# A change to a kernel

A Trainium2 kernel in raw Bass. Each change is traced through the code before it is run; then its result is given, and at the end why.

## The inputs

From the reference program:

~~~python
D_MODEL = 1024
BATCH = 1
SEQ = 512
DEPTH = 2
GRID_W = 64
CTX_LEN = 256
Q_BLOCK = 128
WINDOW = 128
ROPE_BASE = 10000.0
EPS = 1e-6
NEG_INF = -1e30
MLA_HEADS = 8
MLA_NOPE = 64
MLA_ROPE = 32
MLA_V = 64
MLA_Q_RANK = 256
MLA_KV_RANK = 256
GQA_HEADS = 8
GQA_KV_HEADS = 2
GQA_DIM = 64
WIN_HEADS = 8
WIN_KV_HEADS = 2
WIN_DIM = 64
CONV_CH = 512
CONV_K = 3
AB_MIX = MLA_HEADS * MLA_V + GQA_HEADS * GQA_DIM
AB_SPLIT = (MLA_Q_RANK, MLA_KV_RANK, MLA_ROPE,
            GQA_HEADS * GQA_DIM, GQA_KV_HEADS * GQA_DIM, GQA_KV_HEADS * GQA_DIM,
            AB_MIX)
AB_IN = sum(AB_SPLIT)
CD_MIX = WIN_HEADS * WIN_DIM + CONV_CH
CD_SPLIT = (WIN_HEADS * WIN_DIM, WIN_KV_HEADS * WIN_DIM, WIN_KV_HEADS * WIN_DIM,
            CONV_CH, CONV_CH, CONV_CH, CD_MIX)
CD_IN = sum(CD_SPLIT)
PLE_DIM = 256
HEAD_DIM = 128
MIX_WIDTH = D_MODEL
N_HEADS_A = MIX_WIDTH // (2 * HEAD_DIM)
A_QK_DIM = HEAD_DIM // 2
A_V_DIM = HEAD_DIM
N_HEADS_B = MIX_WIDTH // (2 * HEAD_DIM)
QBLK = 128
def setup_inputs(seed=0):
    out = dict(first_inputs(seed))
    for name, value in second_inputs(seed + 1).items():
        if name != "x":
            out[name + "_2"] = value
    return out
def setup_inputs(seed=0):
    import zlib
    import numpy as np
    out = dict(_drawn_inputs(seed))
    spreads = {}
    factors = {'mla_cq_gain': 8.0,
     'mla_ckv_gain': 3.149,
     'mla_q_gain': 8.0,
     'mla_k_gain': 8.0,
     'gqa_q_gain': 8.0,
     'gqa_k_gain': 8.0,
     'win_q_gain': 8.0,
     'win_k_gain': 8.0,
     'win_sink': 8.0,
     'norm_g_2': 5.91,
     'b_forget_2': 8.0,
     'qn_a_2': 8.0,
     'kn_a_2': 8.0,
     'qn_b_2': 8.0,
     'kn_b_2': 8.0,
     'lam_q1_2': 8.0,
     'lam_k1_2': 8.0,
     'lam_q2_2': 2.894,
     'subln_g_2': 8.0,
     'qn_c_2': 8.0,
     'kn_c_2': 8.0}
    for name, (base, spread) in spreads.items():
        noise = np.random.default_rng([zlib.crc32(name.encode()), seed]).standard_normal(out[name].shape)
        drawn = base * np.exp(spread * noise) if base else spread * noise
        out[name] = jnp.asarray(drawn.astype(out[name].dtype))
    for name, factor in factors.items():
        out[name] = (out[name] * factor).astype(out[name].dtype)
    return out
~~~

## The kernel

This version passes the check below. Parts that the changes do not touch are left out, as marked.

~~~python
import math
from contextlib import ExitStack
import numpy as np
import concourse.bass as bass
from concourse import mybir
F32 = mybir.dt.float32
F32R = mybir.dt.float32r
I32 = mybir.dt.int32
ACT = mybir.ActivationFunctionType
ALU = mybir.AluOpType
AX = mybir.AxisListType
P = 128
D = 1024
KT = D // P
NX, NC = 4, 2
NT = NX + NC
# ... lines 17 to 19 left out
CW = 512
# ... lines 21 to 26 left out
def shape_constants():
# ... lines 28 to 43 left out
    for name, half in (("grid64", 16), ("grid32", 8)):
        inv = (np.float32(10000.0) ** (-np.arange(half, dtype=np.float32) / np.float32(half))).astype(np.float32)
        ang = np.stack([row[:, None] * inv, col[:, None] * inv], 1).astype(np.float32)
        both = np.stack([np.cos(ang.astype(np.float64)), np.sin(ang.astype(np.float64))])
        both = both.reshape(2, NX, P, 2, half).transpose(2, 0, 1, 3, 4)
        out[name] = np.ascontiguousarray(both.reshape(P, -1)).astype(np.float32)
# ... lines 50 to 58 left out
class Plan:
    def __init__(self):
        self.chunks, self.units, self.splits = [], [], 0
    def chunk(self, name, w, tiles, lhs, evac, split=True, form="row", kts=KT, slabs=2):
# ... lines 63 to 71 left out
def build(nc, io, out, known):
# ... lines 73 to 85 left out
    def at(name, key):
        if known is None:
            return sem(name), 1
        return sem(name), known[name, key]
    with ctx:
        def sb(name, shape, dt=F32):
            return ctx.enter_context(nc.sbuf_tensor(name, shape, dt))
        def same_place(*tensors):
            sizes, made = [], []
            for group in tensors:
                inner = ExitStack()
                made.append([inner.enter_context(nc.sbuf_tensor(n, s, d)) for n, s, d in group])
                inner.close()
                sizes.append(sum(4 * math.prod(s[1:]) for _, s, _ in group))
            ctx.enter_context(nc.sbuf_tensor(tensors[0][0][0] + "_place", [P, max(sizes) // 4], F32))
            return [t for group in made for t in group]
# ... lines 102 to 109 left out
        gain_c = sb("gain_c", [P, 2, KT])
# ... lines 111 to 117 left out
        silu_pad = sb("silu_pad", [P, KT, 32])
# ... lines 119 to 124 left out
        nlam = sb("nlam", [P, 1])
        ssq = sb("ssq", [P, 96])
        rstd = sb("rstd", [P, 64])
        heads_rstd = sb("heads_rstd", [P, 96])
        row_ssq = sb("row_ssq", [P, 2, 8])
        row_rstd = sb("row_rstd", [P, 8])
# ... lines 131 to 137 stand in the diff
        fcum = sb("fcum", [P, NX, 4])
        fparts = sb("fparts", [P, NX, 4, 2], F32R)
        ang, turns, mod_row = same_place([("ang", [P, NX, 24], F32), ("turns", [P, NX, 24], F32)], [("mod_row", [P, P], F32)])
        rx = sb("rx", [P, NT, D])
        rz = sb("rz", [P, NT, D])
        gate = sb("gate", [P, 2, D])
# ... lines 144 to 150 stand in the diff
             ("k_twice", [P, NT, 2 * P], F32)],
# ... lines 152 to 158 stand in the diff
        qTh, kTh, pr1, prT1, qT2, kT2, pr2, prT2, fk, every, qTs, kTs, mod_w_even, whi_third, wlo_third = same_place(
            [("qTh", [P, 2, NT * P], F32R), ("kTh", [P, 2, NT * P], F32R)] + [(n_, [P, 2, NT * P], F32) for n_ in ("pr1", "prT1")],
            [(n_, [P, 2, NX * P], F32) for n_ in ("qT2", "kT2", "pr2", "prT2")] + [("fk", [P, 2, CW], F32R), ("every", [P, P], F32R)],
            [(n_, [P, 2, NT * P], F32R) for n_ in ("qTs", "kTs")],
            [("mod_w_even", [P, KT, CW], F32)],
            [("whi_third", [P, 2, CW], F32R), ("wlo_third", [P, 2, CW], F32R)])
        cq, gq, kr, buf0, buf1, buf2, pTh, pTl, mod_w_odd = same_place(
            [("cq", [P, NT, CW], F32), ("gq", [P, NT, 768], F32), ("kr", [P, NT, 32], F32)],
            [("buf0", [P, NX, CW], F32), ("buf1", [P, NX, CW], F32), ("buf2", [P, NX, CW], F32)],
            [("pTh", [P, 2, CW], F32R), ("pTl", [P, 2, CW], F32R)],
            [("mod_w_odd", [P, KT, CW], F32)])
        mla_k = rx[:, :, :].rearrange("p t n -> p (t n)")[:, 0:NT * 768].rearrange("p (t n) -> p t n", t=NT)
        buf3 = rx[:, NX:NT, :].rearrange("p a b -> p (a b)").rearrange("p (t n) -> p t n", t=NX)
        buf6 = rz[:, NX:NT, :].rearrange("p a b -> p (a b)").rearrange("p (t n) -> p t n", t=NX)
        colb, colc = buf6, buf3
        colh = cq[:, :, :].rearrange("p t n -> p (t n)")[:, 0:NX * CW].rearrange("p (c n) -> p c n", c=NX)
        colz = rz[:, 0:NX, CW:D]
        psum = ctx.enter_context(nc.psum_tensor("psum", [P, 8, 512], F32))
# ... lines 177 to 205 left out
        def stage(name, items):
            ST[name] = [plan.chunk(f"{name}{i}" if len(items) < 10 else f"{name}_{i}", *it[0], **it[1]) for i, it in enumerate(items)]
        def mod_stage(name, parts):
            stage(name, [((io["mod_w"][i][:, m * P:(m + 1) * P], [0], "silu_c", ("dve", "mod")),
                          dict(split=False, slabs=KT)) for i, m in parts])
# ... lines 211 to 243 left out
        following = {"up": "gqa", "in2": "win", "in3": "diff", "in4": "odd"}
# ... lines 245 to 276 left out
        lhs_of = {"hT": (hTh, hTl, 0), "h2": (h2h, h2l, 0), "cT0": (cTh, cTl, 0), "cT2": (cTh, cTl, 2), "pT": (pTh, pTl, 0)}
# ... lines 278 to 285 left out
        turn = {
            "h1": dict(rows=of_rz, slabs=KT, groups=X6, dst=(hTh, hTl, 0), affine=lambda k, t: modulation_of(0, k, t)),
            "c": dict(rows=lambda t, k: cq[:, t, k * P:(k + 1) * P], slabs=4, groups=X6, dst=(cTh, cTl, 0)),
            "m1": dict(rows=of_rz, slabs=KT, groups=X6, dst=(hTh, hTl, 0)),
            "h2": dict(rows=of_rz, slabs=KT, groups=X6, dst=(hTh, hTl, 0), affine=lambda k, t: modulation_of(1, k, t)),
            "m2": dict(rows=of_rz, slabs=4, groups=X4, dst=(hTh, hTl, 0)),
            "h3": dict(rows=of_rx, slabs=KT, groups=X4, dst=(h2h, h2l, 0), gain=0),
            "m3": dict(rows=of_rz, slabs=KT, groups=X4, dst=(h2h, h2l, 0)),
            "g3": dict(rows=of_rx, slabs=KT, groups=X4, dst=(h2h, h2l, 0)),
            "p3": dict(rows=lambda t, k: buf2[:, t, k * P:(k + 1) * P], slabs=2, groups=X4, dst=(pTh, pTl, 0)),
            "h4": dict(rows=of_rx, slabs=KT, groups=X4, dst=(h2h, h2l, 0), gain=1),
            "m4": dict(rows=of_rz, slabs=KT, groups=X4, dst=(h2h, h2l, 0)),
            "g4": dict(rows=of_rx, slabs=KT, groups=X4, dst=(h2h, h2l, 0)),
# ... lines 299 to 329 left out
        late_turns = {"mla": "m1", "win": "m2", "fox": "m3", "odd": "m4"}
# ... lines 331 to 354 left out
        def units_of(name):
            if name in ("gqa", "mla"):
                return [(h, t) for h in range(8) for t in (0, 4, 1, 5, 2, 3)]
            if name == "diff":
                return [(h, t) for h in range(4) for t in ((3, 0, 2, 1) if h < 3 else (3, 2, 1, 0))]
            return [(h, t) for h in range(4 if name == "fox" else 8) for t in ((3, 0, 2, 1) if name != "win" else XT)]
# ... lines 361 to 367 stand in the diff
        def score_bank(j):
            return 2 * (j % 2)
        def blocks_of(name, t):
            if name in ("gqa", "mla"):
                return ALL if t < NX else CT
            if name == "win":
                return CT + [b for b in (t - 1, t, t + 1) if 0 <= b < NX]
            return list(range(t + 1))
        def bias_of(name, t):
# ... lines 377 to 379 left out
            if name in ("diff", "fox"):
# ... lines 381 to 384 left out
        DK = dict(gqa=64, mla=96, win=64, diff=128, fox=128, odd=128)
        DV = dict(gqa=64, mla=64, win=64, diff=128, fox=128, odd=128)
        SCALE = dict(gqa=64 ** -0.5, mla=96 ** -0.5, win=64 ** -0.5, diff=64 ** -0.5, fox=128 ** -0.5, odd=128 ** -0.5)
        GROUP = dict(gqa=4, mla=1, win=4, diff=1, fox=1, odd=1)
# ... lines 389 to 391 left out
        def q_rows(name, h):
            if name == "gqa":
                return lambda t: gq[:, t, 256 + h * 64:256 + (h + 1) * 64]
            if name == "mla":
                return lambda t: mla_q[:, t, h * 96:(h + 1) * 96]
            if name == "win":
                return lambda t: gq[:, t, 256 + h * 64:256 + (h + 1) * 64]
            if name == "diff":
                return lambda t: buf0[:, t, h * P:(h + 1) * P]
            if name == "fox":
                return lambda t: buf3[:, t, h * P:(h + 1) * P]
            return half(buf0, buf1, h)
        def keys_twice(name):
            return k_twice[:, :, :] if name == "gqa" else k_beside[:, 0:NT, CW:CW + 2 * P]
        def k_rows(name, g):
# ... lines 407 to 410 left out
            if name == "diff":
                return lambda t: buf1[:, t, g * P:(g + 1) * P]
            if name == "fox":
                return lambda t: buf4[:, t, g * P:(g + 1) * P]
            return half(buf2, buf3, g)
        def v_rows(name, h, b):
            if name in ("gqa", "win"):
                return gq[:, b, 128 + (h // 4) * 64:128 + (h // 4 + 1) * 64]
            if name == "mla":
                return cq[:, b, h * 64:(h + 1) * 64]
            if name == "diff":
                return buf2[:, b, h * P:(h + 1) * P]
            if name == "fox":
                return buf5[:, b, h * P:(h + 1) * P]
            return half(buf4, buf5, h)(b)
        STACKED, PARTED = ("gqa", "win"), ("mla",)
        ROUNDED = STACKED + PARTED
        def temps(name):
            if name in STACKED:
                return qTs, kTs, pr1, prT1
            return (qTh, kTh, pr1, prT1) if name in PARTED else (qT2, kT2, pr2, prT2)
        def pair_preps(n_):
            if n_ < 0:
                return []
            name, j = PAIR[n_]
            out_ = [(name, p_) for p_ in prep_times(name).get(j, [])]
            if 12 <= n_ < 15:
# ... lines 438 to 451 stand in the diff
            if name == "gqa":
                return kTg[:, part, a:b]
            if name == "win":
                return kTw[:, a // P:b // P, CW + part * P:CW + (part + 1) * P]
            return temps(name)[1][0:DK[name], g % 2, a:b]
        def shaped(ap, like):
            return ap.rearrange("p (n d) -> p n d", d=P) if len(like.shape) == 3 else ap
        def preps_of(name):
            out_, d = [], (P if name in STACKED else DK[name])
            qT, kT, _, _ = temps(name)
            per = len(units_of(name)) // (len(set(h for h, _ in units_of(name))))
            wide = name in ("gqa", "mla")
            heads = sorted(set(h for h, _ in units_of(name)))
            for h in heads:
                need = next(j for j, (a, _) in enumerate(units_of(name)) if a == h)
# ... lines 467 to 474 left out
                if name == "fox":
                    out_.append((("fk", h, 0), need, (lambda h_: lambda t: f32(fparts[:, t, h_, :]))(h), XT, fk[0:2, h % 2, :], 2))
            return out_
        def prep_times(name):
            at_, preps = {}, preps_of(name)
            nxt = 0
            for p_ in preps:
# ... lines 482 to 485 left out
                heads = [h for h, _ in units_of(name)]
# ... lines 487 to 494 left out
        def parts_of(name, p_):
            key, _, _, tiles, dst, d = p_
            if name in PARTED:
                lo = (qTl if key[0] == "q" else kTl)[0:d, key[1] % 2, tiles[0] * P:(tiles[-1] + 1) * P]
# ... lines 499 to 504 left out
        def copied(name, p_):
            if name in ROUNDED:
                return ("heads_lo", (name, p_[0]))
            if name == "fox":
                return ("heads_copied", (name, p_[0]))
            return ("heads_copied_v" if p_[0] in [q_[0] for q_ in prep_times(name)[-1]] else "heads_copied", (name, p_[0]))
        BEFORE = {"gqa": {("up", 2): (0, 2), ("up", 3): (2, 4)}, "win": {("in2", 5): (0, 2), ("in2", 6): (2, 3)},
                  "diff": {("in3", 7): (0, 1), ("in3", 8): (1, 2)}, "odd": {("in4", 6): (0, 1), ("in4", 7): (1, 2)}}
        LEADS = {("mla", 40): ("out1", 0), ("mla", 43): ("out1", 1), ("win", 2): ("out2", 0), ("win", 3): ("out2", 1),
                 ("fox", 2): ("out3", 0), ("fox", 3): ("out3", 1), ("odd", 2): ("out4", 0), ("odd", 3): ("out4", 1)}
# ... lines 515 to 526 left out
        def prep_bank(name, p_):
            first = [q_[0] for q_ in prep_times(name)[-1]]
            if p_[0] not in first or name == "fox":
# ... lines 530 to 536 left out
        norms = {
# ... lines 538 to 541 left out
            "mq": (lambda t: heads_view(mla_q[:, t, :], 8), 8, 96, "mla_q_gain", ALL, "grid32"),
# ... lines 543 to 555 left out
        def rope_parts(kind, view, t):
            if kind == "grid64":
                v = view.rearrange("p h (b s x) -> p h b s x", b=2, s=2)
                c_, s_ = grid64[:, 0, t], grid64[:, 1, t]
            elif kind == "grid32":
                v = view[:, :, 64:96].rearrange("p h (b s x) -> p h b s x", b=2, s=2)
                c_, s_ = grid32[:, 0, t], grid32[:, 1, t]
            else:
# ... lines 564 to 566 left out
                c_ = cos2[:, t, a:a + half_].unsqueeze(1)
# ... lines 568 to 622 left out
        def _(eng):
# ... lines 624 to 704 left out
            eng.wait_ge(*at("product_v", ("fox", len(units_of("fox")) - 1)))
# ... lines 706 to 721 left out
        def _(eng):
            reader = {}
            def bank_free(b):
                if b in reader:
                    eng.wait_ge(*at(*reader[b]))
            def turn_group(name, k, g):
# ... lines 728 to 731 left out
                for n_, t in enumerate(g):
                    mm = eng.transpose(psum[:, b, n_ * P:(n_ + 1) * P], turn[name]["rows"](t, k), ident[:, :])
                mm.then_inc(*to("turned", (name, k, g[0])))
                reader[b] = ("turn_lo", (name, k, g[0]))
            def product(c, operand_ready, groups_beside):
                hi, lo, slab0 = lhs_of[c["lhs"]]
                w = c["width"]
                for i, u in enumerate(c["units"]):
# ... lines 740 to 743 left out
                    for n_, t in enumerate(c["tiles"]):
# ... lines 745 to 748 left out
                        for k in range(2):
                            slab = slab0 + u["k0"] + k
                            first, last_ = i == 0 and k == 0, end and k == 1
# ... lines 752 to 761 left out
                            mm = eng.matmul(dst, a[1], ww[0], start=False, stop=last_)
                        if end:
                            reader[b] = evac_of(c["name"], t)
                            mm.then_inc(*to("product", (c["name"], t)))
                        elif n_ == n_tiles - 1:
                            mm.then_inc(*to("product", ("unit", u["id"])))
# ... lines 768 to 792 left out
            def first_modulation(p):
                b = 4 if p < 2 else 7
                bank_free(b)
                for k in range(KT):
                    if k % 4 == 0:
                        eng.wait_ge(*at(f"load_m{p}{k // 4}", 1))
                    for m in range(4):
                        mm = eng.matmul(psum[32 * m:32 * m + 32, b, 0:P], silu_pad[:, k, :], mod_w(p)[:, k, m * P:(m + 1) * P],
                                        start=k == 0, stop=k == KT - 1)
                mm.then_inc(*to("first_mod", p))
# ... lines 803 to 821 left out
            def modulation_unit(c):
# ... lines 823 to 826 left out
                for k in range(KT):
                    q = 32 * (k % 4)
                    mm = eng.matmul(psum[q:q + 32, b, 0:P], silu_pad[:, k, :], w_[:, k, :], start=k < 4, stop=k >= 4)
                mm.then_inc(*to("unit_used", u["id"]))
# ... lines 831 to 837 left out
            def spread_gate(i, s, j):
                eng.wait_ge(*at("evac_dve", (last_of_mod[i]["name"], 0)))
                bank_free(7)
                for k in range(4):
                    col = modc[:, i, 16 + 4 * j + k, s:s + 1].broadcast_to([P, P])
                    mm = eng.matmul(psum[:, 7, k * P:(k + 1) * P], col, ident[:, :], start=True, stop=True)
                mm.then_inc(*to("spread", (i, s, j)))
                reader[7] = ("spread_copied", (i, s, j))
            def keep_clock(n_):
                bank_free(6)
                for _ in range(n_):
                    mm = eng.transpose(psum[:, 6, 0:P], ident[:, :], ident[:, :])
                kept[0] += 1
                mm.then_inc(*to("clock_kept", kept[0]))
            kept = [0]
            def running_sums():
# ... lines 854 to 858 left out
                mm = eng.matmul(psum[:, 7, 16:32], ones, gates, start=True, stop=True)
                mm.then_inc(*to("cumsum", 0))
# ... lines 861 to 869 left out
            def prep(name, p_):
                key, _, rows, tiles, _, d = p_
# ... lines 872 to 879 left out
                for n_, t in enumerate(tiles):
                    mm = eng.transpose(psum[0:m_, b, n_ * P:(n_ + 1) * P], rows(t), ident[:, :])
                mm.then_inc(*to("heads_turned", (name, key)))
                reader[b] = copied(name, p_)
            def attention(name):
# ... lines 885 to 893 left out
                for j in range(n_units + lag + 1):
                    if j < n_units:
# ... lines 896 to 920 left out
                        for a, b, c0 in spans:
                            dst = psum_flat[:, s0 * 512 + c0:s0 * 512 + c0 + b - a]
                            if name in STACKED:
                                eng.matmul(shaped(dst, ks(a, b)), q_, ks(a, b), start=True, stop=False)
                                mm = eng.matmul(shaped(dst, kl(a, b)), q_, kl(a, b), start=False, stop=True)
                            elif name in PARTED:
                                eng.matmul(dst, q_, ks(a, b), start=True, stop=False)
                                eng.matmul(dst, q_, kTl[0:dk, h % 2, a:b], start=False, stop=False)
                                mm = eng.matmul(dst, qTl[0:dk, h % 2, t * P:(t + 1) * P], ks(a, b), start=False, stop=True)
                            else:
                                mm = eng.matmul(dst, q_, ks(a, b), start=True, stop=True)
                        mm.then_inc(*to("scores", (name, j)))
# ... lines 933 to 939 left out
                    if lag <= j < n_units + lag:
# ... lines 941 to 944 left out
                        for b0, b1, bk in ((0, nb0, 4), (nb0, nb, 5)):
                            if b0 >= nb:
                                continue
                            bank_free(bk)
                            for b in range(b0, b1):
                                mm = eng.transpose(psum[:, bk, (b - b0) * P:(b - b0 + 1) * P], pr[:, i % 2, b * P:(b + 1) * P], ident[:, :])
                            mm.then_inc(*to("probs_turned", (name, i, int(b0 > 0))))
                            reader[bk] = ("probs_a" if b0 == 0 else "probs_b", (name, i))
                    if lag < j:
# ... lines 954 to 959 left out
                        bank_free(6)
                        for n_, b in enumerate(bl):
                            mm = eng.matmul(psum[:, 6, 0:dv], prT[:, i % 2, n_ * P:(n_ + 1) * P], v_rows(name, h, b),
                                            start=n_ == 0, stop=n_ == len(bl) - 1)
                        mm.then_inc(*to("product_v", (name, i)))
                        reader[6] = ("mixed", (name, i))
# ... lines 966 to 974 left out
            def pair_attention():
                for name in ("diff", "fox"):
# ... lines 977 to 980 left out
                for n_ in range(len(PAIR) + BEHIND_SCORES + 1):
                    if n_ < len(PAIR):
# ... lines 983 to 988 left out
                        if name == "diff":
                            for m in range(2):
                                part = slice(64 * m, 64 * m + 64)
                                bank_free(s0 + m)
                                eng.matmul(psum[:, s0 + m, 0:w], qT2[part, h % 2, cols], kT2[part, h % 2, 0:w], start=True, stop=True)\
                                   .then_inc(*to("scores", (name, j, m)))
                                reader[s0 + m] = ("exps", (name, j, m))
                        else:
                            bank_free(s0)
# ... lines 998 to 1000 left out
                            reader[s0] = ("exps", (name, j, 0))
# ... lines 1002 to 1006 left out
                        if n_ == 6:
                            running_sums()
                    i = n_ - BEHIND_SCORES
                    if 0 <= i < len(PAIR):
                        name, j, h, t, w = pair_size(i)
                        eng.wait_ge(*at(*(("joined", j) if name == "diff" else ("exps", (name, j, 0)))))
                        bank_free(4 + i % 2)
                        for b in range(t + 1):
                            mm = eng.transpose(psum[:, 4 + i % 2, b * P:(b + 1) * P], pair_probs(i, 0, b * P, (b + 1) * P), ident[:, :])
                        mm.then_inc(*to("probs_turned", (name, j)))
                        reader[4 + i % 2] = ("probs_act", (name, j))
                    i = n_ - BEHIND_SCORES - 1
# ... lines 1019 to 1029 stand in the diff
            eng.transpose(psum[:, 7, 0:16], silu_tmp, ident[0:16, 0:16]).then_inc(*to("c_turned", 0))
            reader[6], reader[7] = ("mod_b_copied", 0), ("c_copied", 0)
            eng.wait_ge(*at("c_copied", 0))
            first_modulation(0)
            turn_first(0)
            for group in groups_of("h1", 0, 2, XT):
                turn_group("h1", *group)
# ... lines 1037 to 1041 left out
            reader[1] = ("vector", ("row_rstd", "2"))
# ... lines 1043 to 1056 left out
        def _(eng):
            def split_hi(u):
# ... lines 1059 to 1063 left out
                eng.activation(hi_of(u)[:, :, 0:w], wraw[:, u["id"] % RAW, :, 0:w], ACT.Copy).then_inc(*to("split_hi", u["id"]))
            def pieces(kind, t):
                def z(c0, c1, at_=0):
                    return (c0, c1, rz[:, t, at_:at_ + c1 - c0], ACT.Silu)
                def copy(dst, c0=0):
                    return (c0, c0 + dst.shape[-1], dst, ACT.Copy)
                return {
# ... lines 1071 to 1074 left out
                    "mq0": lambda: [copy(mla_q[:, t, 0:384])], "mq1": lambda: [copy(mla_q[:, t, 384:768])],
# ... lines 1076 to 1080 left out
                    "qb": lambda: [copy(buf3[:, t, :])], "kb": lambda: [copy(buf4[:, t, :])],
                    (2560, 2946): lambda: [copy(buf5[:, t, 0:386])],
                    (2946, 3332): lambda: [copy(buf5[:, t, 386:512]), copy(flog[:, t, :], 126), z(130, 386)],
                    (3332, 3716): lambda: [z(0, 384, 256)], (3716, 4100): lambda: [z(0, 384, 640)],
                    "q0": lambda: [copy(buf0[:, t, :])], "q1": lambda: [copy(buf1[:, t, :])], "k0": lambda: [copy(buf2[:, t, :])],
                    "k1": lambda: [copy(buf3[:, t, :])], "v0": lambda: [copy(buf4[:, t, :])], "v1": lambda: [copy(buf5[:, t, :])],
                    "sig0": lambda: [(0, 512, rz[:, t, 0:512], ACT.Sigmoid)], "sig1": lambda: [(0, 512, rz[:, t, 512:1024], ACT.Sigmoid)],
                }[kind]()
            def evacuate(c, t, n_):
                b, w, kind = c["banks"][n_], c["width"], c["evac"][1]
                eng.wait_ge(*at("product", (c["name"], t)))
                src, scale = psum[:, b, 0:w], 1.0
                if c["name"][:3] in ("in3", "in4"):
                    scale = row_rstd[:, t:t + 1]
                    eng.wait_ge(*at("vector", ("row_rstd", c["name"][2])))
                if kind in ("mkv0", "mkv1"):
                    h0 = 4 * (kind == "mkv1")
                    both = src.rearrange("p (h d) -> p h d", h=4)
                    eng.activation(mla_k[:, t, :].rearrange("p (h d) -> p h d", h=8)[:, h0:h0 + 4, 0:64], both[:, :, 0:64], ACT.Copy)\
                       .then_inc(*to("mla_keys", (t, h0)))
                    eng.activation(cq[:, t, h0 * 64:(h0 + 4) * 64].rearrange("p (h d) -> p h d", h=4), both[:, :, 64:128], ACT.Copy)\
# ... lines 1102 to 1104 left out
                for n2, (a, b2, dst, fn) in enumerate(parts):
                    key = (c["name"], t) if n2 == len(parts) - 1 else (c["name"], t, n2)
                    eng.activation(dst, src[:, a:b2], fn, scale=scale).then_inc(*to("evac_act", key))
# ... lines 1108 to 1110 left out
            def turn_hi(name, k0, k1, tiles=None):
                tr = turn[name]
                hi, _, s0 = tr["dst"]
                for k, g in groups_of(name, k0, k1, tiles):
# ... lines 1115 to 1119 left out
                    scale = gain_c[:, tr["gain"], k:k + 1] if "gain" in tr else 1.0
# ... lines 1121 to 1152 left out
            def prep(name, p_):
                key, _, _, tiles, dst, d = p_
                if name not in ROUNDED and name != "fox" and p_[0] in [q_[0] for q_ in prep_times(name)[-1]]:
# ... lines 1156 to 1158 left out
                eng.activation(out_, shaped(psum[0:out_.shape[0], prep_bank(name, p_), 0:len(tiles) * P], out_), ACT.Copy)\
                   .then_inc(*to("heads_copied", (name, key)))
            def square_rows(tag, tiles, halves=(0, 1)):
                for j in halves:
                    for t in tiles:
                        for w_ in rows_ready[tag](t, j):
                            eng.wait_ge(*at(*w_))
                        eng.activation(rz[:, t, j * CW:(j + 1) * CW], rx[:, t, j * CW:(j + 1) * CW], ACT.Square,
                                       accum_out=row_ssq[:, j, t:t + 1]).then_inc(*to("row_squares", (tag, j, t)))
            def attention(name):
# ... lines 1169 to 1171 left out
                for j in range(len(units) + lag):
# ... lines 1173 to 1178 left out
                    if j < len(units):
# ... lines 1180 to 1182 left out
                        if j >= 2:
                            t2 = units[j - 2][1]
                            last_half = ("probs_turned", (name, j - 2, int(len(blocks_of(name, t2)) > first_blocks(name, t2))))
                            eng.wait_ge(*at(*last_half))
                        if name == "win":
                            eng.activation(psum_flat[:, s0 * 512 + w:s0 * 512 + w + 1], nsink[:, h:h + 1], ACT.Copy)\
# ... lines 1189 to 1191 left out
                        eng.activation(pr[:, j % 2, 0:w], psum_flat[:, s0 * 512:s0 * 512 + w], ACT.Exp,
                                       bias=nmax[:, j % 4:j % 4 + 1], scale=-1.0,
                                       accum_out=rsum[:, j % 4:j % 4 + 1]).then_inc(*to("exps", (name, j)))
                    if j >= lag:
# ... lines 1196 to 1198 left out
                        if nb > nb0:
                            eng.wait_ge(*at("probs_turned", (name, i, 1)))
                            if i >= 2:
                                eng.wait_ge(*at("product_v", (name, i - 2)))
                            eng.activation(prT[:, i % 2, nb0 * P:nb * P], psum[:, 5, 0:(nb - nb0) * P], ACT.Copy)\
# ... lines 1204 to 1213 left out
                    if name == "win" and r == 5 and 0 <= c < NX:
                        eng.wait_ge(*at("convolved", c))
                        eng.activation(hTh[:, 4 + c, 0:CW], colb[:, c, :], ACT.Copy).then_inc(*to("conv_hi", c))
            def pair_attention():
                for n_ in range(len(PAIR) + BEHIND_SCORES + 1):
                    if n_ < len(PAIR):
                        for what in pair_preps(n_):
                            prep(*what)
# ... lines 1222 to 1229 stand in the diff
                            eng.activation(pair_probs(n_, m, 0, w), psum[:, score_bank(n_) + m, 0:w], ACT.Exp, bias=nmax[:, c_:c_ + 1], scale=-1.0,
                                           accum_out=rsum[:, c_:c_ + 1]).then_inc(*to("exps", (name, j, m)))
                        if (name, j) in LEADS:
                            lead, k = LEADS[name, j]
                            split_hi(ahead_of(lead)[k])
                    i = n_ - BEHIND_SCORES
                    if 0 <= i < len(PAIR):
                        name, j, h, t, w = pair_size(i)
                        eng.wait_ge(*at("probs_turned", (name, j)))
                        if i >= 2:
                            eng.wait_ge(*at("product_v", PAIR[i - 2]))
                        eng.activation(prT2[:, i % 2, 0:w], psum[:, 4 + i % 2, 0:w], ACT.Copy).then_inc(*to("probs_act", (name, j)))
                    i = n_ - BEHIND_SCORES - 1
# ... lines 1243 to 1249 stand in the diff
                if n_ >= 1:
                    eng.wait_ge(*at("mod_turned", order_of_mod[n_ - 1]["name"]))
                eng.wait_ge(*at("unit_used", c["units"][-1]["id"]))
                eng.activation(mod_row[:, :], psum[:, c["banks"][0], 0:P], ACT.Copy).then_inc(*to("mod_rows", c["name"]))
            def spread(i, s_, j):
                if (i, j) == (1, 0):
# ... lines 1256 to 1258 left out
                eng.activation(gate[:, s_, j * CW:(j + 1) * CW], psum[:, 7, :], ACT.Copy).then_inc(*to("spread_copied", (i, s_, j)))
# ... lines 1260 to 1262 left out
            eng.activation(mod_b[:, :, :].rearrange("p i k -> p (i k)"), psum[:, 6, 0:48], ACT.Copy).then_inc(*to("mod_b_copied", 0))
            eng.wait_ge(*at("silu_zero", 0))
            eng.wait_ge(*at("c_turned", 0))
            eng.activation(silu_pad[:, :, 0:2], psum[:, 7, 0:16].rearrange("p (s k) -> p k s", s=2), ACT.Copy).then_inc(*to("c_copied", 0))
            def first_rows(p):
                eng.wait_ge(*at("first_mod", p))
                eng.activation(gate[:, 0, p * P:(p + 1) * P], psum[:, 4 if p < 2 else 7, 0:P], ACT.Copy).then_inc(*to("first_rows", p))
            def scaled_row(tag, t):
                eng.wait_ge(*at("vector", ("row_rstd", tag)))
                eng.activation(rz[:, t, :], rx[:, t, :], ACT.Copy, scale=row_rstd[:, t:t + 1]).then_inc(*to("rows_act", ("rows", tag, t)))
# ... lines 1273 to 1307 left out
            def log_gates(where):
                if where == ("in3", 0, 3):
                    square_rows("3", XT)
                if where == ("in3", 7, 2):
                    eng.wait_ge(*at("vector", ("fabs",)))
                    eng.activation(fexp[:, :, :], fexp[:, :, :], ACT.Exp, scale=-1.0).then_inc(*to("f_exp", 0))
                    eng.wait_ge(*at("f_exp", 0))
                    eng.activation(fexp[:, :, :], fexp[:, :, :], ACT.Ln, bias=1.0).then_inc(*to("f_exp", 1))
            products("out2", "in3", beside=log_gates)
# ... lines 1317 to 1323 left out
        def _(eng):
# ... lines 1325 to 1351 left out
            def norm_stats(name, tiles):
                view, h, d, _, _, _ = norms[name]
# ... lines 1354 to 1365 left out
            def norm_scale(name, t, i):
                view, h, d, g, _, _ = norms[name]
# ... lines 1368 to 1375 left out
            def norm_rope(name, t):
                view, h, d, _, _, kind = norms[name]
                if kind is None or t not in XT:
                    return
                x1, x2, c_, s_ = rope_parts(kind, view(t), t)
                _, _, nb, hf = x1.shape
# ... lines 1382 to 1451 left out
            def evacuate(c, t, n_):
# ... lines 1453 to 1462 left out
                c0 = CW * int(kind[-1])
# ... lines 1464 to 1493 left out
            def log_gates():
# ... lines 1495 to 1498 left out
            def running_sums():
# ... lines 1500 to 1518 left out
            def first_head(name, p_):
                if name in ROUNDED:
                    return low(name, p_)
                key, _, _, tiles, dst, d = p_
                eng.wait_ge(*at("heads_turned", (name, key)))
                eng.tensor_copy(dst, psum[0:d, prep_bank(name, p_), 0:len(tiles) * P]).then_inc(*note("heads_copied_v", (name, key)))
            def pair_attention():
                for p_ in prep_times("diff")[-1]:
                    first_head("diff", p_)
                for n_ in range(len(PAIR) + BEHIND_SCORES + 1):
                    if n_ < len(PAIR):
                        name, j, h, t, w = pair_size(n_)
                        for m in range(2 if name == "diff" else 1):
                            c_, sc = pair_column(n_, m), psum[:, score_bank(n_) + m, 0:w]
                            eng.wait_ge(*at("scores", (name, j, m)))
# ... lines 1534 to 1543 stand in the diff
                        if name == "diff":
                            ratio, first, second = rinv[:, r + 1:r + 2], pair_probs(i, 0, 0, w), pair_probs(i, 1, 0, w)
                            after_last()
                            eng.tensor_scalar(ratio, ratio, rsum[:, c_:c_ + 1], nlam[:, :], ALU.mult, ALU.mult).then_inc(*small())
# ... lines 1548 to 1555 stand in the diff
                        h_ = SUB_SUMS[n_]
                        eng.wait_ge(*at("squares_g", ("sub", h_)))
                        after_last()
                        eng.tensor_reduce(ssq[:, 4 * h_:4 * h_ + 4], squares[:, 0:CW].rearrange("p (t d) -> p t d", t=NX), AX.X, ALU.add)\
                           .then_inc(*note("vector", ("reduced", "sub", h_)))
                        if h_ == 3:
                            for r in range(5):
                                root_steps("sub", r)
                    i = n_ - BEHIND_SCORES - 1
                    if 0 <= i < len(PAIR) and PAIR[i][0] == "fox":
                        name, j, h, t, w = pair_size(i)
# ... lines 1567 to 1573 stand in the diff
                units = units_of(name)
                lag = LAG
                preps = prep_times(name)
                for p_ in preps[-1] if name in BEFORE and name != "gqa" else ():
                    first_head(name, p_)
                for j in range(len(units) + lag + 1):
                    if j < len(units):
# ... lines 1581 to 1596 left out
                    if lag <= j < len(units) + lag:
                        i = j - lag
                        nb = first_blocks(name, units[i][1])
                        eng.wait_ge(*at("probs_turned", (name, i, 0)))
# ... lines 1601 to 1603 left out
                    if lag < j:
                        i = j - lag - 1
                        h, t = units[i]
                        rs, ri = rsum[:, i % 4:i % 4 + 1], rinv[:, i % 4:i % 4 + 1]
# ... lines 1608 to 1614 left out
                        eng.scalar_tensor_tensor(out=dst, in0=o, scalar=ri, in1=dst, op0=ALU.mult, op1=ALU.mult)\
                           .then_inc(*note("mixed", (name, i)))
# ... lines 1617 to 1625 left out
            def second_halves(tiles):
                for t in tiles:
                    eng.wait_ge(*at(f"load_x{t // 2 * 2}", 0))
                    after_last()
                    x = rx[:, t, CW:D]
                    eng.tensor_tensor_reduce(rz[:, t, CW:D], x, x, 1.0, 0.0, ALU.mult, ALU.add, row_ssq[:, 1, t:t + 1]).then_inc(*small())
# ... lines 1632 to 1702 left out
            def reduce_heads(n_, t):
                _, h, d, _, _, _ = norms[n_]
# ... lines 1705 to 1708 left out
            def query_squares(tiles):
                view, h, d, _, _, _ = norms["mq"]
# ... lines 1711 to 1786 left out
        def _(eng):
# ... lines 1788 to 1806 left out
            def mla_norms():
                view, h, d, _, _, _ = norms["mk"]
# ... lines 1809 to 1816 left out
                for name, roots in (("mq", heads_rstd[:, 0:48]), ("mk", heads_rstd[:, 48:96])):
                    view, h, d, g, _, kind = norms[name]
# ... lines 1819 to 1828 left out
            def conv():
                eng.wait_ge(*at("vector", ("normed", "wq", NX - 1)))
                for c in range(NX):
# ... lines 1832 to 1837 left out
                    for tap, to_, from_ in ((0, slice(1, CW), slice(0, CW - 1)), (2, slice(0, CW - 1), slice(1, CW))):
                        after_last()
                        eng.tensor_scalar(squares[:, 0:CW], u, conv_w[:, tap, c:c + 1], None, ALU.mult).then_inc(*small())
# ... lines 1841 to 1846 left out
            def sub_norms():
                view, h, d, g, _, _ = norms["sub"]
# ... lines 1849 to 1854 left out
                for h_ in range(h):
                    eng.wait_ge(*at("mixed_act", ("diff", last_unit("diff", h_))))
# ... lines 1857 to 1862 left out
                for t in XT:
# ... lines 1864 to 1867 left out
                    eng.tensor_tensor(rz[:, t, 0:CW], rz[:, t, 0:CW], buf6[:, t, :], ALU.mult).then_inc(*note("gpsimd", ("subln", t)))
            def rope(name, t):
                view, h, _, _, _, kind = norms[name]
                x1, x2, c_, s_ = rope_parts(kind, view(t), t)
                _, _, nb, hf = x1.shape
# ... lines 1873 to 1953 left out
    for _ in range(2):
# ... lines 1955 to 1961 left out
~~~

## The check

Each version is built for the chip and then run in the instruction-level simulator with its race detector on. The run must end, and the outputs must be finite and agree with the reference within bounds. A version can fail by a data race, a semaphore race, a deadlock, NaN or inf, wrong values, a read of memory that it has not written, or a refusal by the build. The simulator fills memory that was never written with NaN and refuses most reads of bytes that still belong to an earlier tile. The race detector takes semaphore waits and drains, with what follows from them, as order. Queue order serves between TensorE's matmuls and transposes, except in the row-tile case below; on another engine it does not order a compute instruction's write after an earlier compute instruction's read, whatever the distance. It also counts as data races, when nothing orders them, two engines on one PSUM bank and 32-partition quadrant, reads included; two matmuls from different row tiles of one tiling mode into one bank and quadrant; and two Pool instructions in which different Q7 cores both read or both write the same 16 partitions, the cores being counted from each operand's start partition. A wait on an engine's compute instruction covers its earlier compute instructions. Most reads of SBUF or PSUM bytes last written under another tensor's name are refused, padding included.

## Change 1, to the kernel above

~~~diff
--- before.py
+++ after.py
@@ -131,7 +131,7 @@
         newton = sb("newton", [P, 96])
         nmax = sb("nmax", [P, 4])
         rsum = sb("rsum", [P, 4])
-        rinv = sb("rinv", [P, 8])
+        rinv = sb("rinv", [P, 16])
         flog = sb("flog", [P, NX, 4])
         fneg = sb("fneg", [P, NX, 4])
         fexp = sb("fexp", [P, NX, 4])
@@ -144,7 +144,7 @@
         squares = sb("squares", [P, 768])
         lamv = squares[:, 64:320].rearrange("p (a n) -> p a n", a=4)
         mod_b_rows, cvec, silu_tmp = squares[0:48, 384:512], squares[0:16, 512:640], squares[0:16, 640:768]
-        hTh, hTl, h2h, buf4, h2l, buf5, cTh, cTl, mla_q, k_twice, kTg, qTl, kTl, _, k_beside, kTw, both = same_place(
+        hTh, hTl, h2h, buf4, h2l, buf5, cTh, cTl, mla_q, k_twice, kTg, qTl, kTl, _, k_beside, kTw, both, _, both_low = same_place(
             [("hTh", [P, KT, NT * P], F32R), ("hTl", [P, KT, NT * P], F32R)],
             [("h2h", [P, KT, CW], F32R), ("buf4", [P, NX, CW], F32), ("h2l", [P, KT, CW], F32R), ("buf5", [P, NX, CW], F32)],
             [("cTh", [P, 4, NT * P], F32R), ("cTl", [P, 4, NT * P], F32R), ("mla_q", [P, NT, 768], F32),
@@ -152,7 +152,7 @@
             [("kTg", [P, 2, NT * P], F32R), ("qTl", [P, 2, NT * P], F32R), ("kTl", [P, 2, NT * P], F32R)],
             [("beside_hi", [P, KT, NT * P], F32), ("k_beside", [P, KT, NT * P], F32)],
             [("kTw", [P, KT, NT * P], F32R)],
-            [("both", [P, KT, CW], F32)])
+            [("both", [P, KT, CW], F32), ("both_gap", [P, NX, CW], F32), ("both_low", [P, KT, CW], F32)])
         wraw = sb("wraw", [P, RAW, 2, CW])
         whi = sb("whi", [P, SPL, 2, CW], F32R)
         wlo = sb("wlo", [P, SPL, 2, CW], F32R)
@@ -361,7 +361,7 @@
         KEEP = {"win": {0: 4, 1: 10}}
         LAG = 1
         PAIR = [("diff", j) for j in range(16)] + [("fox", j) for j in range(16)]
-        BEHIND_SCORES = 2
+        BEHIND_SCORES = 3
         def first_blocks(name, t):
             n_ = len(blocks_of(name, t))
             return n_ if n_ <= 2 else n_ // 2
@@ -438,14 +438,18 @@
                 out_.append(("fox", prep_times("fox")[-1][n_ - 12]))
             return out_
         def pair_probs(n_, m, a, b):
-            return both[:, 2 + 2 * (n_ % 3) + m, a:b]
+            if PAIR[n_][0] == "fox":
+                return both_low[:, 2 + n_ % 4, a:b]
+            return both[:, 2 * (n_ % 4) + m, a:b]
+        def pair_bank(n_):
+            return 1 if PAIR[n_][0] == "fox" and n_ % 2 else 6
         def pair_column(n_, m):
             return 2 * (n_ % 2) + m if PAIR[n_][0] == "diff" else n_ % 4
         def pair_size(n_):
             name, j = PAIR[n_]
             h, t = units_of(name)[j]
             return name, j, h, t, (t + 1) * P
-        SUB_SUMS = {8: 0, 12: 1, 16: 2, 20: 3}
+        SUB_SUMS = {9: 0, 13: 1, 17: 2, 21: 3}
         def keys_of(name, g, part, a, b):
             if name in STACKED and g == 0:
                 return kTs[:, part, a:b]
@@ -1019,11 +1023,12 @@
                     if 0 <= i < len(PAIR):
                         name, j, h, t, w = pair_size(i)
                         eng.wait_ge(*at("probs_act", (name, j)))
-                        bank_free(6)
+                        b6 = pair_bank(i)
+                        bank_free(b6)
                         for b in range(t + 1):
-                            mm = eng.matmul(psum[:, 6, 0:P], prT2[:, i % 2, b * P:(b + 1) * P], v_rows(name, h, b), start=b == 0, stop=b == t)
+                            mm = eng.matmul(psum[:, b6, 0:P], prT2[:, i % 2, b * P:(b + 1) * P], v_rows(name, h, b), start=b == 0, stop=b == t)
                         mm.then_inc(*to("product_v", (name, j)))
-                        reader[6] = ("mixed_act" if name == "diff" else "mixed", (name, j))
+                        reader[b6] = ("mixed_act" if name == "diff" else "mixed", (name, j))
             eng.wait_ge(*at("load_c", 3))
             eng.transpose(psum[:, 6, 0:48], mod_b_rows, ident[0:48, 0:48]).then_inc(*to("mod_b_turned", 0))
             eng.wait_ge(*at("silu_c", 0))
@@ -1222,8 +1227,8 @@
                         name, j, h, t, w = pair_size(n_)
                         if late_turn(name, j) is not None:
                             turn_hi(*late_turn(name, j))
-                        if n_ >= 3:
-                            eng.wait_ge(*at("probs_turned", PAIR[n_ - 3]))
+                        if n_ >= 4:
+                            eng.wait_ge(*at("probs_turned", PAIR[n_ - 4]))
                         for m in range(2 if name == "diff" else 1):
                             c_ = pair_column(n_, m)
                             eng.wait_ge(*at("nmax", (name, j, m)))
@@ -1243,7 +1248,7 @@
                     if 0 <= i < len(PAIR) and PAIR[i][0] == "diff":
                         name, j, h, t, w = pair_size(i)
                         eng.wait_ge(*at("product_v", (name, j)))
-                        eng.activation(buf6[:, t, h * P:(h + 1) * P], psum[:, 6, 0:P], ACT.Copy, scale=rinv[:, 2 * (i % 4):2 * (i % 4) + 1])\
+                        eng.activation(buf6[:, t, h * P:(h + 1) * P], psum[:, pair_bank(i), 0:P], ACT.Copy, scale=rinv[:, 2 * (i % 8):2 * (i % 8) + 1])\
                            .then_inc(*to("mixed_act", (name, j)))
             def mod_rows(c):
                 n_ = order_of_mod.index(c)
@@ -1534,10 +1539,12 @@
                             after_last()
                             eng.tensor_tensor_reduce(sc, sc, bias_of(name, t), 1.0, 3.0e38, ALU.add, ALU.min, nmax[:, c_:c_ + 1])\
                                .then_inc(*note("nmax", (name, j, m)))
+                    if n_ in (2, 6):
+                        (log_gates if n_ == 2 else running_sums)()
                     i = n_ - 1
                     if 0 <= i < len(PAIR):
                         name, j, h, t, w = pair_size(i)
-                        r, c_, last_ = 2 * (i % 4), pair_column(i, 0), int(name == "diff")
+                        r, c_, last_ = 2 * (i % 8), pair_column(i, 0), int(name == "diff")
                         eng.wait_ge(*at("exps", (name, j, last_)))
                         after_last()
                         eng.reciprocal(rinv[:, r:r + 1 + last_], rsum[:, c_:c_ + 1 + last_]).then_inc(*note("vector", ("inverse", i)))
@@ -1548,8 +1555,6 @@
                             after_last()
                             eng.scalar_tensor_tensor(out=first, in0=second, scalar=ratio, in1=first, op0=ALU.mult, op1=ALU.add)\
                                .then_inc(*note("joined", j))
-                    if n_ in (2, 7):
-                        (log_gates if n_ == 2 else running_sums)()
                     if n_ < len(PAIR) and late_turn(*PAIR[n_]) is not None:
                         turn_lo(*late_turn(*PAIR[n_]))
                     if n_ in SUB_SUMS:
@@ -1567,7 +1572,7 @@
                         eng.wait_ge(*at("product_v", (name, j)))
                         after_last()
                         dst = rz[:, t, CW + h * P:CW + (h + 1) * P]
-                        eng.scalar_tensor_tensor(out=dst, in0=psum[:, 6, 0:P], scalar=rinv[:, 2 * (i % 4):2 * (i % 4) + 1], in1=dst,
+                        eng.scalar_tensor_tensor(out=dst, in0=psum[:, pair_bank(i), 0:P], scalar=rinv[:, 2 * (i % 8):2 * (i % 8) + 1], in1=dst,
                                                  op0=ALU.mult, op1=ALU.mult).then_inc(*note("mixed", (name, j)))
             def attention(name, beside=lambda j: None):
                 _, _, _, prT = temps(name)
~~~

### Trace

**Step 1. Hunks.**
- `rinv` grows from [P, 8] to [P, 16].
- The `hTh` place gains names `_` and `both_low`, and the last group gains `both_gap` and `both_low`.
- `BEHIND_SCORES` goes from 2 to 3.
- `pair_probs`: diff uses `both` slabs 2*(n%4)+m; fox uses `both_low` slabs 2+n%4. New `pair_bank`: bank 1 for odd fox, else 6. `SUB_SUMS` keys each move up by one.
- PE: the product goes to `pair_bank(i)`, with `reader[b6]`.
- ACT: the wait becomes `probs_turned` of n-4; `mixed_act` reads the new bank and `rinv` column 2*(i%8).
- DVE: `log_gates`/`running_sums` move ahead of the reciprocal, the latter from trip 7 to trip 6; `r` becomes 2*(i%8).
- DVE fox mixing uses the new bank and column.

**Step 2. Unpacking and bytes.** The groups yield 2+4+4+3+2+1+3 = 19 tensors. The left side has the 17 old names plus `_` and `both_low`, 19. The last group is 16384 + 8192 + 16384 = 40960 bytes, while the first is 2*24576 = 49152, so the place does not grow. `both` covers 0..16383, exactly `h2h`; `both_gap` covers `buf4`; `both_low` covers 24576..40959, exactly `h2l`. Does anything clobber fox's keys and values? `buf4` lies under the unwritten gap and `buf5` starts at 40960. Both stay intact. `rinv` adds 32 bytes; the full total cannot be formed.

**Step 3. First writes over h2h and h2l.** Slabs 0 and 1 of `both` are new to diff. In3's matmuls read `h2h` and `h2l`. At n=0 ACT waits `nmax`; DVE reached that through `scores`, which PE issued after in3's matmuls. A wait on a compute instruction covers that engine's earlier compute instructions, so PE reads, and DVE's own reads and low-part writes, are complete. The same chain covers `both_low` at n=16.

**Step 4. Probability slot reuse.** n=0 uses slabs 0,1; n=3 uses 6,7; n=4 returns to 0,1. ACT waits `probs_turned` of `PAIR[0]` first. PE issues that at its trip 3, after waiting `joined` 0, which also finishes DVE's read of slab 1. Middle: n=16 writes low slab 2, n=19 slab 5, n=20 slab 2 after `probs_turned` of 16, issued at PE trip 19. Last: n=31 writes slab 5 after the transposes of 27. The m=1 slab is read only by DVE, and `joined` closes it. Every transpose reads [0:w], which the Exp wrote under the same name.

**Step 5. Late m3 turns.** They write `h2h` and `h2l`. Fox occupies `both_low` slabs 2 to 5; could a late turn hit those? `late_turn` is left out. The old code kept fox probabilities in `h2h` slabs 2, 4 and 6 while these turns ran, which fits turns confined to slabs 0 and 1. Diff's last use of slabs 0,1 is n=12, transposed at PE trip 15. The m3 rows 0..3 need `subln`, hence `mixed_act` of diff 15, hence its product at PE trip 19. The turned group comes later still, and ACT and DVE wait on it. After fox, DVE writes low slabs 2..5 behind turned groups that follow PE's last fox transpose. Nothing printed overlaps.

**Step 6. Queue cycle.** At trip n PE does scores n, transposes n-3, product n-4.
- Scores n need exps n-2, an earlier ACT trip.
- Transposes n-3 need `joined` n-3, from DVE trip n-2, and `probs_act` n-5 for the bank.
- Product n-4 needs `probs_act` n-4, from ACT trip n-1, and bank 6's `mixed_act` n-5, also trip n-1.
- ACT trip n needs nmax n, `probs_turned` n-3 and `product_v` n-5 and n-4; PE needs none of those ACT results first.

The last trip is 35: product 31, then its mixing. No cycle appears.

**Step 7. Bank 1.** Fox scores use banks 0 and 2 through `reader[s0]`, each w ≤ 512 columns, one bank. Product 17 is the first in bank 1, at PE trip 21. Is diff still in it? The bank's last score use is diff 14, m=1, with reader `exps` (diff, 14, 1), and `bank_free(b6)` waits it or any later reader registered. Product 19 then waits `mixed` 17, done by DVE at trip 21; product 18 in bank 6 waits `mixed` 16. If a hidden prep or turn uses bank 1, `bank_free` and `reader` serialize it. DVE may read PSUM here, with one PSUM input.

**Step 8. rinv, rsum, nmax.** ACT reads `rinv` of diff i at trip i+4. DVE rewrites the column with i+8, after waiting exps i+8, which ACT queues after `mixed_act` i. Would completion hold? The wait covers earlier ACT instructions, so yes. ACT's read of fresh `rinv` is ordered by `joined`, then PE, then `product_v`. Columns reach 15. For `rsum`, exps n waits nmax n, after DVE's reads of rsum n-2 in trip n-1. For `nmax`, DVE waited exps n-2 in trip n-1. At the crossing, fox 16 takes column 0 after diff 14, fox 17 column 1, likewise covered.

**Step 9. Moved DVE blocks.** At trip 6 DVE now waits for PE's sums after nmax 6. PE issues `running_sums()` in its own trip 6, after scores 6 and before transposes 3. Can PE need anything DVE does later in trip 6? Scores 6 need exps 4, done in earlier trips; gates come from trip 2. Its bank 7 reader is hidden. An ACT result behind ACT's trip-6 `probs_turned` would already lock the old order, since PE transposes follow the sums. The reciprocal after the block has `after_last()`. `log_gates` depends on `f_exp`, issued by ACT before pair attention.

**Step 10. Sub-norm sums.** Head 0 ends with diff 3, mixed by ACT at trip 7; DVE waits squares at 9. Head 3 ends with diff 15, mixed at 19; DVE waits at 21. Neither wait holds up its own producer. However, `turn_lo` precedes the `SUB_SUMS` block in DVE's trip, so a late m3 turn at n=21 exactly would now lock, where n=20 was the old edge. The table is left out; only that single unit would newly fail.

**Step 11. Weighing.** No printed line gives a fault. The riskiest new access is diff and fox probabilities over `h2h` slabs 0,1 and `h2l` slabs 2..5. `eng.wait_ge(*at("probs_turned", PAIR[n_ - 4]))` closes reuse, and PE order ahead of the m3 turns closes the handover. Next comes bank 1, closed by `bank_free(b6)`. The residual risk is the hidden late-turn schedule. The forecast is a pass.

Verdict before the run: it passes the check (chance of passing: 82 in 100).

### Result

The version passed the check. It also gave the right result on a Trainium2 chip.

## Why change 1 passed

A near version failed with a data race:

~~~text
PsumBankConflict: PSUM bank conflict (core 0): PE WRITE(psum) and the earlier Activation READ(psum) both use PSUM bank 6, partitions 0-31, and nothing orders them: the earlier instruction is Activation instruction #769 and engine PE is only synchronized with Activation instructions through #768.
Prior Instruction I-13161 : ACT Activation wait:S[product_v]>=130 out=[dt.float32@rz_set+4096:[[6144, 128], [1, 128]]] in=[dt.float32@psum_set+3200:[[4096, 128], [1, 128]], 0, dt.float32@rinv_set+2:[[16, 128], [1, 1]], 0] func=ActivationFunctionType.Copy  update:S[mixed_act]++1
[cut]
~~~

From that version to this one (the hunks that bear on the fault; one other is left out):

~~~diff
--- before.py
+++ after.py
@@ -442,8 +442,6 @@
                 return both_low[:, 2 + n_ % 4, a:b]
             return both[:, 2 * (n_ % 4) + m, a:b]
-        def pair_out(n_):
-            return psum[:, 6, (n_ % 2) * P:(n_ % 2 + 1) * P]
-        def pair_mixed(n_):
-            return ("mixed_act" if PAIR[n_][0] == "diff" else "mixed", PAIR[n_])
+        def pair_bank(n_):
+            return 1 if PAIR[n_][0] == "fox" and n_ % 2 else 6
         def pair_column(n_, m):
             return 2 * (n_ % 2) + m if PAIR[n_][0] == "diff" else n_ % 4
@@ -1026,12 +1024,10 @@
                         name, j, h, t, w = pair_size(i)
                         eng.wait_ge(*at("probs_act", (name, j)))
-                        if i >= 2:
-                            eng.wait_ge(*at(*pair_mixed(i - 2)))
-                        else:
-                            bank_free(6)
+                        b6 = pair_bank(i)
+                        bank_free(b6)
                         for b in range(t + 1):
-                            mm = eng.matmul(pair_out(i), prT2[:, i % 2, b * P:(b + 1) * P], v_rows(name, h, b), start=b == 0, stop=b == t)
+                            mm = eng.matmul(psum[:, b6, 0:P], prT2[:, i % 2, b * P:(b + 1) * P], v_rows(name, h, b), start=b == 0, stop=b == t)
                         mm.then_inc(*to("product_v", (name, j)))
-                        reader[6] = pair_mixed(i)
+                        reader[b6] = ("mixed_act" if name == "diff" else "mixed", (name, j))
             eng.wait_ge(*at("load_c", 3))
             eng.transpose(psum[:, 6, 0:48], mod_b_rows, ident[0:48, 0:48]).then_inc(*to("mod_b_turned", 0))
@@ -1253,5 +1249,5 @@
                         name, j, h, t, w = pair_size(i)
                         eng.wait_ge(*at("product_v", (name, j)))
-                        eng.activation(buf6[:, t, h * P:(h + 1) * P], pair_out(i), ACT.Copy, scale=rinv[:, 2 * (i % 8):2 * (i % 8) + 1])\
+                        eng.activation(buf6[:, t, h * P:(h + 1) * P], psum[:, pair_bank(i), 0:P], ACT.Copy, scale=rinv[:, 2 * (i % 8):2 * (i % 8) + 1])\
                            .then_inc(*to("mixed_act", (name, j)))
             def mod_rows(c):
~~~

The place most easily broken is the product's PSUM bank. PE writes product i+1 soon after product i, while ACT or DVE still reads product i. Here `bank_free(b6)` waits for the bank's last recorded reader. `reader[b6]` is then set to this product's `mixed_act` or `mixed`. Diff product 2 in bank 6 therefore waits for `mixed_act` of diff 1. Odd fox products use bank 1, so each of the two banks takes every second fox product.

The near version put products in two halves of bank 6 through `pair_out` and, from unit 2 on, guarded the bank only by `pair_mixed(i - 2)`. In the message, `psum_set+3200` is 6*512+128, the odd half. `rinv_set+2` and `rz_set+4096` (t 0, head 0) make the reader diff unit 1. The message does not print the PE instruction. It is product 2: any other later write to bank 6 waits for unit 1's `mixed_act`, through `pair_mixed(i - 2)` or `reader[6]`. Product 2 had waited for `mixed_act` of unit 0 and for `probs_act` of unit 2, which ACT issues just before `mixed_act` of unit 1; that fits the order reaching #768 and not #769.

The rule comes from the PSUM page and the message alike: two engines must be ordered per bank and 32-partition quadrant, and disjoint columns do not help. The page reports error 1004 and wrong reads for such overlaps on trn2. The near version on a chip: not run. This version was right there.

The trace in hindsight. The forecast was right. Steps 6 and 7 decided it: product n-4 needs `mixed_act` n-5, product 18 waits `mixed` 16, and product 19 waits `mixed` 17, all recounted. Step 11 ranked the slab reuse above the bank, though the near run failed at the bank. Steps 5, 9 and 10 rested on left-out lines: `late_turn`, the reader of bank 7 and the body of `running_sums`. The pass settles for the simulator that no late turn locks at n=21, that the moved sums do not deadlock, and that no hidden user of bank 1 or of the probability slabs collides.

To carry over. When a change moves matmul outputs between PSUM banks or splits a bank into halves, check that each write waits for the last reader of the whole bank and quadrant, not only the last reader of the same columns.
